# Reordered SGU v-chunk evacuation, first norm spread moved into the last v chunk, and deferred square sums at the end of the first MLP

A Trainium2 kernel in raw Bass, reviewed for correctness before it was run.

## The reference

~~~python
import math
import jax
import jax.numpy as jnp
from jax import lax
import numpy as np
D_MODEL = 1024
BATCH = 1
SEQ = 512
DEPTH = 2
DEC_BATCH = 1
DEC_SEQ = 64
PAST_LEN = 1024
CHUNK = 64
N_MIXERS = 2
N_A = (DEPTH + 1) // 2
N_B = DEPTH // 2
SGU_CHUNK = 128
D_SGU = 2 * D_MODEL
SGU_GROUP_DIM = 128
SGU_GROUPS = D_SGU // SGU_GROUP_DIM
N_HEADS = 16
Q_LORA = 384
KV_LORA = 256
NOPE_DIM = 64
ROPE_DIM = 32
V_DIM = 64
QK_DIM = NOPE_DIM + ROPE_DIM
ATTN_SCALE = 1.0 / math.sqrt(QK_DIM)
ROPE_BASE = 10000.0
Q_BLOCK = 128
D_FF = 4 * D_MODEL
EPS = 1e-6
NEG_INF = -1e30
kernel_name = 'streaming_sgu_mla_hybrid_step'
def rms_norm(x, g):
    xf = x.astype(jnp.float32)
    y = xf * lax.rsqrt(jnp.mean(xf * xf, axis=-1, keepdims=True) + EPS)
    return (y * g.astype(jnp.float32)).astype(x.dtype)
def rope(x, pos):
    half = ROPE_DIM // 2
    inv = ROPE_BASE ** (-jnp.arange(half, dtype=jnp.float32) / half)
    ang = pos.astype(jnp.float32)[:, None] * inv[None, :]
    ang = ang.reshape((ang.shape[0],) + (1,) * (x.ndim - 3) + (half,))
    cos, sin = jnp.cos(ang), jnp.sin(ang)
    xf = x.astype(jnp.float32)
    x1, x2 = xf[..., :half], xf[..., half:]
    return jnp.concatenate([x1 * cos - x2 * sin, x1 * sin + x2 * cos], axis=-1).astype(x.dtype)
def chunk_causal_mask(n):
    c = jnp.arange(n) // CHUNK
    return c[:, None] >= c[None, :]
def sgu_mixer(h, w_in, norm_g, w_s, b_s, w_out, rows):
    B, S, _ = h.shape
    z = jax.nn.gelu(h @ w_in, approximate=False)
    u, v = jnp.split(z, 2, axis=-1)
    v = rms_norm(v, norm_g)
    ws = w_s[:, :rows, :rows] * chunk_causal_mask(rows).astype(w_s.dtype)[None]
    vg = v.reshape(B, S // rows, rows, SGU_GROUPS, SGU_GROUP_DIM)
    mixed = jnp.einsum('gij,bcjgd->bcigd', ws, vg) + b_s[:, :rows].T[None, None, :, :, None]
    y = u * mixed.reshape(B, S, D_SGU)
    return y @ w_out, v
def mla_project(h, pos, w_in, q_norm_g, kv_norm_g, w_uq, q_nope_g, q_rope_g, k_rope_g):
    B, S, _ = h.shape
    a = h @ w_in
    c_q, c_kv, k_r = jnp.split(a, [Q_LORA, Q_LORA + KV_LORA], axis=-1)
    c_q = rms_norm(c_q, q_norm_g)
    c_kv = rms_norm(c_kv, kv_norm_g)
    k_r = rope(rms_norm(k_r, k_rope_g), pos)
    q = (c_q @ w_uq).reshape(B, S, N_HEADS, QK_DIM)
    q_nope = rms_norm(q[..., :NOPE_DIM], q_nope_g)
    q_rope = rope(rms_norm(q[..., NOPE_DIM:], q_rope_g), pos)
    return q_nope, q_rope, c_kv, k_r
def mla_expand(c_kv, w_ukv, k_nope_g):
    B, S, _ = c_kv.shape
    kv = (c_kv @ w_ukv).reshape(B, S, N_HEADS, NOPE_DIM + V_DIM)
    k_nope = rms_norm(kv[..., :NOPE_DIM], k_nope_g)
    return k_nope, kv[..., NOPE_DIM:]
def mla_attend(q_nope, q_rope, k_nope, k_rope, v, mask):
    s = (jnp.einsum('bqhd,bkhd->bhqk', q_nope, k_nope, preferred_element_type=jnp.float32)
         + jnp.einsum('bqhr,bkr->bhqk', q_rope, k_rope, preferred_element_type=jnp.float32)) * ATTN_SCALE
    if mask is not None:
        s = jnp.where(mask, s, NEG_INF)
    p = jax.nn.softmax(s, axis=-1).astype(v.dtype)
    return jnp.einsum('bhqk,bkhd->bqhd', p, v)
def mla_prompt_attention(q_nope, q_rope, k_nope, k_rope, v):
    B, S = q_nope.shape[:2]
    nq = S // Q_BLOCK
    qn_b = q_nope.reshape(B, nq, Q_BLOCK, N_HEADS, NOPE_DIM).transpose(1, 0, 2, 3, 4)
    qr_b = q_rope.reshape(B, nq, Q_BLOCK, N_HEADS, ROPE_DIM).transpose(1, 0, 2, 3, 4)
    k_chunk = jnp.arange(S) // CHUNK
    def one_block(args):
        bi, qn, qr = args
        q_chunk = (bi * Q_BLOCK + jnp.arange(Q_BLOCK)) // CHUNK
        mask = k_chunk[None, :] <= q_chunk[:, None]
        return mla_attend(qn, qr, k_nope, k_rope, v, mask[None, None])
    o = lax.map(one_block, (jnp.arange(nq), qn_b, qr_b))
    return o.transpose(1, 0, 2, 3, 4).reshape(B, S, N_HEADS * V_DIM)
def sqrelu_mlp(h, w_up, w_down):
    return jnp.square(jax.nn.relu(h @ w_up)) @ w_down
def setup_inputs(seed: int = 0) -> dict:
    key = jax.random.key(seed)
    ks = jax.random.split(key, 24)
    def nrm(k, shape, scale):
        return jax.random.normal(k, shape, jnp.float32) * scale
    def gain(k, shape):
        return 1.0 + 0.1 * jax.random.normal(k, shape, jnp.float32)
    return {
        'x_prompt': nrm(ks[0], (BATCH, SEQ, D_MODEL), 1.0),
        'x_sample': nrm(ks[1], (DEC_BATCH, DEC_SEQ, D_MODEL), 1.0),
        'cache_kv_latent': nrm(ks[2], (N_B, DEC_BATCH, PAST_LEN, KV_LORA), 1.0),
        'cache_k_rope': nrm(ks[3], (N_B, DEC_BATCH, PAST_LEN, ROPE_DIM), 1.0),
        'mix_norm_g': gain(ks[4], (DEPTH, D_MODEL)),
        'mlp_norm_g': gain(ks[5], (DEPTH, D_MODEL)),
        'sgu_w_in': nrm(ks[6], (N_A, D_MODEL, 2 * D_SGU), D_MODEL ** -0.5),
        'sgu_norm_g': gain(ks[7], (N_A, D_SGU)),
        'sgu_w_s': nrm(ks[8], (N_A, SGU_GROUPS, SGU_CHUNK, SGU_CHUNK), 0.5 * SGU_CHUNK ** -0.5),
        'sgu_b_s': gain(ks[9], (N_A, SGU_GROUPS, SGU_CHUNK)),
        'sgu_w_out': nrm(ks[10], (N_A, D_SGU, D_MODEL), D_SGU ** -0.5),
        'mla_w_in': nrm(ks[11], (N_B, D_MODEL, Q_LORA + KV_LORA + ROPE_DIM), D_MODEL ** -0.5),
        'mla_q_norm_g': gain(ks[12], (N_B, Q_LORA)),
        'mla_kv_norm_g': gain(ks[13], (N_B, KV_LORA)),
        'mla_w_uq': nrm(ks[14], (N_B, Q_LORA, N_HEADS * QK_DIM), Q_LORA ** -0.5),
        'mla_w_ukv': nrm(ks[15], (N_B, KV_LORA, N_HEADS * (NOPE_DIM + V_DIM)), KV_LORA ** -0.5),
        'mla_q_nope_g': gain(ks[16], (N_B, NOPE_DIM)),
        'mla_q_rope_g': gain(ks[17], (N_B, ROPE_DIM)),
        'mla_k_nope_g': gain(ks[18], (N_B, NOPE_DIM)),
        'mla_k_rope_g': gain(ks[19], (N_B, ROPE_DIM)),
        'mla_w_o': nrm(ks[20], (N_B, N_HEADS * V_DIM, D_MODEL), (N_HEADS * V_DIM) ** -0.5),
        'mlp_w_up': nrm(ks[21], (DEPTH, D_MODEL, D_FF), D_MODEL ** -0.5),
        'mlp_w_down': nrm(ks[22], (DEPTH, D_FF, D_MODEL), D_FF ** -0.5),
    }
def reference(x_prompt, x_sample, cache_kv_latent, cache_k_rope, mix_norm_g, mlp_norm_g,
              sgu_w_in, sgu_norm_g, sgu_w_s, sgu_b_s, sgu_w_out,
              mla_w_in, mla_q_norm_g, mla_kv_norm_g, mla_w_uq, mla_w_ukv,
              mla_q_nope_g, mla_q_rope_g, mla_k_nope_g, mla_k_rope_g, mla_w_o,
              mlp_w_up, mlp_w_down):
    n_prompt = x_prompt.shape[1]
    n_new = x_sample.shape[1]
    pos_prompt = jnp.arange(n_prompt)
    pos_sample = PAST_LEN + jnp.arange(n_new)
    xp, xs = x_prompt, x_sample
    lat_p, kr_p, lat_s, kr_s, sgu_v_s = [], [], [], [], []
    for i in range(DEPTH):
        j = i // N_MIXERS
        hp = rms_norm(xp, mix_norm_g[i])
        hs = rms_norm(xs, mix_norm_g[i])
        if i % N_MIXERS == 0:
            sgu_w = (sgu_w_in[j], sgu_norm_g[j], sgu_w_s[j], sgu_b_s[j], sgu_w_out[j])
            mp, _ = sgu_mixer(hp, *sgu_w, SGU_CHUNK)
            ms, v_new = sgu_mixer(hs, *sgu_w, n_new)
            sgu_v_s.append(v_new)
        else:
            proj = (mla_w_in[j], mla_q_norm_g[j], mla_kv_norm_g[j], mla_w_uq[j],
                    mla_q_nope_g[j], mla_q_rope_g[j], mla_k_rope_g[j])
            qn, qr, c, kr = mla_project(hp, pos_prompt, *proj)
            kn, v = mla_expand(c, mla_w_ukv[j], mla_k_nope_g[j])
            mp = mla_prompt_attention(qn, qr, kn, kr, v) @ mla_w_o[j]
            lat_p.append(c)
            kr_p.append(kr)
            qn, qr, c, kr = mla_project(hs, pos_sample, *proj)
            c_all = jnp.concatenate([cache_kv_latent[j], c], axis=1)
            kr_all = jnp.concatenate([cache_k_rope[j], kr], axis=1)
            kn, v = mla_expand(c_all, mla_w_ukv[j], mla_k_nope_g[j])
            o = mla_attend(qn, qr, kn, kr_all, v, None)
            ms = o.reshape(o.shape[0], n_new, N_HEADS * V_DIM) @ mla_w_o[j]
            lat_s.append(c)
            kr_s.append(kr)
        xp = xp + mp
        xs = xs + ms
        xp = xp + sqrelu_mlp(rms_norm(xp, mlp_norm_g[i]), mlp_w_up[i], mlp_w_down[i])
        xs = xs + sqrelu_mlp(rms_norm(xs, mlp_norm_g[i]), mlp_w_up[i], mlp_w_down[i])
    new_kv_latent_prompt = jnp.stack(lat_p)
    new_k_rope_prompt = jnp.stack(kr_p)
    new_kv_latent_sample = jnp.stack(lat_s)
    new_k_rope_sample = jnp.stack(kr_s)
    new_sgu_v_sample = jnp.stack(sgu_v_s)
    return (xp, xs, new_kv_latent_prompt, new_k_rope_prompt, new_kv_latent_sample, new_k_rope_sample, new_sgu_v_sample)
_drawn_inputs = setup_inputs
def setup_inputs(seed=0):
    import zlib
    import numpy as np
    out = dict(_drawn_inputs(seed))
    spreads = {}
    factors = {'cache_k_rope': 3.539,
     'mla_q_norm_g': 8.0,
     'mla_q_nope_g': 8.0,
     'mla_q_rope_g': 8.0,
     'mla_k_nope_g': 8.0}
    for name, (base, spread) in spreads.items():
        noise = np.random.default_rng([zlib.crc32(name.encode()), seed]).standard_normal(out[name].shape)
        drawn = base * np.exp(spread * noise) if base else spread * noise
        out[name] = jnp.asarray(drawn.astype(out[name].dtype))
    for name, factor in factors.items():
        out[name] = (out[name] * factor).astype(out[name].dtype)
    return out
~~~

## The kernel before

This version passed the check below.

Parts that the change does not touch are left out, as marked.

~~~python
from contextlib import ExitStack
import numpy as np
import concourse.bass as bass
from concourse import mybir
F32 = mybir.dt.float32
F32R = mybir.dt.float32r
ALU = mybir.AluOpType
ACT = mybir.ActivationFunctionType
AX_X = mybir.AxisListType.X
P = 128
D = 1024
KD = D // P
SEQ, DEC, PAST = 512, 64, 1024
T = SEQ + DEC
TH = T // 2
NT = 5
ROWS = [P] * 4 + [DEC]
CHUNK = 64
DS = 2 * D
GROUPS = DS // P
DFF = 4 * D
HEADS, NOPE, ROPE, VD = 16, 64, 32, 64
QK = NOPE + ROPE
QL, KL = 384, 256
KEYS = SEQ + PAST + DEC
KT_N = 13
SKEYS = PAST + DEC
EPS = 1e-6
MASKED = -1e30
SCALE = 1.0 / float(QK) ** 0.5
HG = 4
NG = HEADS // HG
UNIT = 1024
SLOTS = 4
SCRATCH = 26112
U_V = 0
U_SGU = 16
U_MLP0 = 48
U_IN = 112
U_GRP = 120
U_O = 136
U_MLP1 = 144
UNITS = 208
ORDER8 = (0, 4, 1, 5, 2, 6, 3, 7)
PAIRS = 4
PRODUCTS = 7
QUARTER = 8 + PAIRS * PRODUCTS
POOL_LOW, DVE_LOW = (1, 2, 3, 5, 6), (0, 4)
Q_LOW = 4 + PAIRS * len(POOL_LOW) + 4
Q_CAST = 4 + PAIRS * PRODUCTS + 4
Q_DVE_LOW = PAIRS * len(DVE_LOW)
Q_HID = 3 * PAIRS
# ... lines 53 to 57 left out
D_IN = D_MLP0 + 4 * QUARTER
D_GRP, D_O, D_MLP1 = D_IN + 8, D_IN + 24, D_IN + 32
L_MLP0 = U_MLP0 + 4
L_IN = L_MLP0 + 4 * Q_LOW - 4
L_GRP, L_O, L_MLP1 = L_IN + 8, L_IN + 24, L_IN + 36
PROMPT = [("prompt", h, b) for h in range(HG) for b in range(4)]
ITEMS = PROMPT[:3] + [("sample", 0, 0), ("sample", 1, 0)] + PROMPT[3:]
NI = len(ITEMS)
SAMPLE_ITEM = 3
PIECES = []
# ... lines 68 to 72 left out
NP = len(PIECES)
EVEN_PIECES = (NP + 1) // 2
RING = 3
SCORE_BANK, PIECE_BANK, OUT_BANK = 0, 3, 6
OUTS = [("prompt", 0), ("sample", 0), ("prompt", 1), ("prompt", 2), ("sample", 1), ("prompt", 3)]
NO = len(OUTS)
# ... lines 79 to 104 left out
ORDER = attention_order()
ACT_ORDER = []
# ... lines 107 to 129 left out
SCORE_PLAN = score_banks()
def build_trunk(nc, xt, gains, stream, ws, bs, sgu_gcol, sgu_grow, cache_ct, cache_krt, lat_g, q_nope_g,
                q_rope_g, k_nope_g, rope_cs, mask_rows, out_x, out_kv, out_kr, out_v):
    with ExitStack() as ctx:
        sem_of = lambda name: ctx.enter_context(nc.semaphore(name))
# ... lines 135 to 140 left out
        cursor[0] = (base0 + 31) // 32 * 32
        def place(name, shape, dt, at):
            return nc.alloc_sbuf_tensor_at(name, shape, dt, offset=at)
        def new(name, shape, dt=F32):
# ... lines 145 to 156 left out
        LAT = QL + KL + ROPE
# ... lines 158 to 186 left out
            assert bump[0] <= r_at + SCRATCH, name
            return place(name, shape, dt, at)
        rms_bc = scratch("rms_bc", [P, T])
        sq_sum = scratch("sq_sum", [P, T])
        act_t = scratch("act_t", [P, 2, T])
        mixed = scratch("mixed", [P, T])
        diag = scratch("diag", [P, NT, P])
        v_out = scratch("v_out", [DEC, DS])
        junk = scratch("junk", [P, 512])
        bump[0] = r_at
        q_tok = scratch("q_tok", [P, NT, HG, QK])
        rope_a = scratch("rope_a", [P, NT, HG, ROPE])
        rope_b = scratch("rope_b", [P, NT, HG, ROPE])
        k_sq = scratch("k_sq", [P, 2, HG * NOPE])
        q_sq = scratch("q_sq", [P, 2, HG * QK])
        k_norm = scratch("k_norm", [P, 3, HG, NOPE])
        bump[0] = r_at
        probs = scratch("probs", [P, RING, SEQ])
        probs_s = scratch("probs_s", [P, 2, SKEYS])
# ... lines 206 to 235 left out
        ps = ctx.enter_context(nc.psum_tensor("ps", [P, 8, 512], F32))
# ... lines 237 to 332 left out
        TILE_BANKS = (2, 0)
        STAT = 7
        SETUPS = 7
        CONSTS = 6
        FILL = 6
        WARM, WARM_BANK = 16, 2
        S1_BANK, S2_BANK = 7, 3
        def halves(a):
            return a.rearrange("p (n c) -> p n c", n=2)
        def tile_psum(slot):
            b = TILE_BANKS[slot]
            return ps[:, b:b + 2, 0:TH]
        def cols(t):
            return slice(t * P, t * P + ROWS[t])
        def bank_of(chunk, t):
            return t - 3 if t >= 3 else 2 + 3 * (chunk % 2) + t
        def block_of(w, b):
            return w[:, b // 2, (b % 2) * 512:(b % 2) * 512 + 512]
        def factor(i, b):
            top, low = 2 * i % SLOTS, 2 * i % SLOTS + 1
            return (ps[:, S1_BANK, :], raw[:, top, 0:512], raw[:, top, 512:UNIT], w_sum[:, i % 2, :], second_sum(i),
                    raw[:, low, 512:UNIT], raw[:, low, 0:512])[b]
        def second_sum(i):
            return ps[:, S2_BANK, :] if i else w_sum[:, 2, :]
# ... lines 357 to 382 left out
        def latent_target(L):
# ... lines 384 to 386 left out
            return cT_hi, cT_lo, (t * P if t < 4 else SEQ + PAST)
        def take_piece(eng, copy, p, g, piece_set):
            item, tiles = PIECES[p]
            w = len(tiles) * P
            eng.wait_ge(piece_turned, g * NP + (p + 1))
            if p >= RING:
                eng.wait_ge(pv_done, g * NP + (p - RING + 1))
            copy(turned[:, p % RING, 0:w], ps[:, PIECE_BANK + p % RING, 0:w]).then_inc(piece_set, 1)
        def piece_set(p):
            return piece_odd if p % 2 else piece_even
# ... lines 397 to 425 left out
        def _(pool):
# ... lines 427 to 438 left out
            def split(u, n, i, first=False, done_shift=0, high_shift=0):
# ... lines 440 to 444 left out
                pool.wait_ge(raw_loaded[u], 16 if first else loads)
                nc.gpsimd.tensor_scalar(w_hi[:, u, :], raw[:, u, :], 1.0, 0.0, ALU.mult, ALU.add).then_inc(split_hi, 1)
                pool.wait_ge(split_hi, n + (high_shift + 1))
                nc.gpsimd.tensor_tensor(w_lo[:, u, :], raw[:, u, :], w_hi[:, u, :].bitcast(F32),
# ... lines 449 to 451 left out
            LATER = dict(done_shift=D_IN - U_IN, high_shift=-(U_IN - U_MLP0))
# ... lines 453 to 488 left out
            with pool.Fori(0, NG, 1) as g:
# ... lines 490 to 497 left out
                for steps, tiles, rows in ((8, slice(0, 4), P), (11, slice(4, 5), DEC)):
                    rope_products(tiles, rows)
                    pool.wait_ge(q_step, g * 11 + steps)
                    nc.gpsimd.tensor_tensor(q_tok[0:rows, tiles, :, NOPE:QK], rope_a[0:rows, tiles],
                                            rope_b[0:rows, tiles], ALU.add).then_inc(q_ready, 1)
                for u in range(SLOTS):
                    split(u, g * SLOTS + (U_GRP + SLOTS + u), g + (U_GRP + SLOTS) // SLOTS, **LATER)
# ... lines 505 to 511 left out
        def _(pe):
# ... lines 513 to 533 left out
            H = (h_hi, h_lo)
            HID = (hid_hi, hid_lo)
            def norm_sums(s):
                if s == 0:
                    pe.wait_ge(first_sq_added, 2 * KD)
                else:
                    pe.wait_ge(sq_added, 9 * s + 1)
                for t in range(NT):
                    last = nc.tensor.matmul(ps[0:ROWS[t], STAT, t:t + 1], sq_sum[:, cols(t)], ones[:, 0:1],
                                            start=True, stop=True)
                last.then_inc(stat_summed, 1)
            def norm_spread(n):
                pe.wait_ge(diag_set, n + 1)
                for t in range(NT):
                    r = ROWS[t]
                    out = ps[:, 5, t * P:(t + 1) * P] if t < 4 else ps[:, 6, 0:DEC]
                    last = nc.tensor.matmul(out, ones[0:r, :], diag[0:r, t, 0:r], start=True, stop=True)
                last.then_inc(rms_spread, 1)
            def packed(out, k, r_hi, r_lo, first, last):
                nc.tensor.matmul(out, h_pair[:, k, :], r_hi, start=first, stop=False, skip_group_check=True)
                return nc.tensor.matmul(out[0:DEC], h_hi[:, k, SEQ:T], r_lo, start=False, stop=last,
                                        skip_group_check=True)
            def token_chunk(chunk, parity, first_unit, width, between=None, h_count=None, tiles=None,
                            halves_apart=False, pack=False):
                for j in range(4):
                    pe.wait_ge(split_lo, first_unit + j + 1)
                    if h_count:
                        pe.wait_ge(h_ready, h_count + 2 * j + 2)
                    for t in range(NT):
                        if j == 0:
                            pe.wait_ge(tok_read, chunk * 5 + t + (1 if t < 3 else 6))
                            if tiles is not None and t in (0, 3):
                                pe.wait_ge(tile_read, tiles + (1 if t == 0 else 2))
                        for k2 in range(2):
                            k = j + 4 * k2 if halves_apart else 2 * j + k2
                            if h_count == 0 and t == 0:
                                pe.wait_ge(h_ready, k + 1)
                            w = slice(k2 * 512, k2 * 512 + width)
                            if pack and t == NT - 1:
                                last = packed(ps[:, bank_of(parity, t), 0:width], k, w_hi[:, j, w], w_lo[:, j, w],
# ... lines 574 to 580 left out
                    if between and j in between:
                        between[j]()
            pe.sem_inc(tile_read, 2)
            pe.sem_inc(tok_read, 10)
            pe.sem_inc(mix_read, 4)
            pe.wait_ge(ones_set, 1)
            for _ in range(WARM):
                nc.tensor.matmul(ps[:, WARM_BANK, 0:P], ones[:], ones[:], start=True, stop=True)
            token_chunk(0, 0, 0, 512, h_count=0,
                        between={2: lambda: norm_sums(0), 3: lambda: norm_spread(0)})
            pe.wait_ge(var_set, 2)
            pe.wait_ge(rms_bc_set, 2)
            pe.wait_ge(pair_set, 2)
            for c in range(1, 4):
                token_chunk(c, c % 2, 4 * c, 512, pack=True)
            with pe.Fori(0, 2, 1) as half:
                pe.reg_mov(filled, half * 48 + 48)
                pe.wait_ge(set_up, SETUPS)
                pe.wait_ge(half_loaded, filled)
                with pe.Fori(0, 2, 1) as i:
                    for u in range(4):
                        f = half * 16 + i * 4 + u
                        g = half * 8 + i * 4 + u
                        m = i * 4 + u
                        feature_tile(u, f, f + U_SGU, H, h_ready, KD)
                        pe.wait_ge(tok_read, 10 + 20)
                        pe.wait_ge(vn_ready, g * 2 + 2)
                        pe.wait_ge(mix_read, g * 2 + 2)
# ... lines 609 to 632 left out
            def mlp(f0, l0, dve_l0, b0, h_count, s, spread_n):
                def up(q, j):
                    return j % 4, q * QUARTER + (f0 + j), q * Q_LOW + (l0 - 4 + j)
                def down(q):
                    with pe.Fori(0, 2, 1) as i2:
                        for par in range(2):
                            X, Y, Z = (4, 5, 6) if par == 0 else (0, 1, 2)
# ... lines 640 to 908 left out
        def _(dve):
            def norm_stats(s):
                dve.wait_ge(stat_summed, s + 1)
                nc.vector.tensor_scalar(var_tok[:, 0:4], ps[:, STAT, 0:4], 1.0 / D, EPS, ALU.mult,
                                        ALU.add).then_inc(var_set, 1)
                nc.vector.tensor_scalar(var_tok[0:DEC, 4:5], ps[0:DEC, STAT, 4:5], 1.0 / D, EPS, ALU.mult,
                                        ALU.add).then_inc(var_set, 1)
                dve.wait_ge(var_set, 2 * s + 2)
                nc.vector.reciprocal(inv_tok[:], var_tok[:]).then_inc(inv_set, 1)
# ... lines 918 to 924 left out
            def fold_samples(n, out, bank):
                width = out.shape[1]
                dve.wait_ge(fold_set, n + 1)
                nc.vector.tensor_tensor(out, ps[0:DEC, bank, 0:width], mixed[0:DEC, 0:width], ALU.add).then_inc(folded, 1)
            def clear_sums():
                nc.vector.memset(sq_sum[:], 0.0).then_inc(sq_added, 1)
            def low_part(m, s, nth=None):
                nth = m if nth is None else nth
                dve.wait_ge(h_hi_set, nth + (8 * s + 1))
                xm, hm, lm = x[:, ds(m, 1), :], h_hi[:, ds(m, 1), :], h_lo[:, ds(m, 1), :]
                nc.vector.scalar_tensor_tensor(out=lm, in0=xm, scalar=gains_sb[:, s, ds(m, 1)],
                                               in1=hm.bitcast(F32), op0=ALU.mult,
                                               op1=ALU.subtract).then_inc(h_ready, 1)
            def add_square(m, slot, s, nth=None):
                nth = m if nth is None else nth
                dve.wait_ge(x_sq, nth + (8 * s - 7))
                dve.wait_ge(sq_added, nth + (9 * s - 7))
                nc.vector.tensor_tensor(sq_sum[:], sq_sum[:], act_t[:, slot, :], ALU.add).then_inc(sq_added, 1)
            def next_operand(m, slot, s, nth=None):
                low_part(m, s, nth)
                add_square(m, slot, s, nth)
            def add_to_x(u, m, f, n):
                dve.wait_ge(unit_done, n + 1)
                dve.wait_ge(tile_read, f + 2)
                xm = x[:, ds(m, 1), :].rearrange("p o (n c) -> p (o n) c", n=2)
                nc.vector.tensor_tensor(xm, tile_psum(u % 2), xm, ALU.add).then_inc(tile_read, 1)
            nc.vector.memset(ws_sb[CHUNK:P, :, 0:CHUNK], 0.0).then_inc(set_up, 1)
            clear_sums()
# ... lines 953 to 955 left out
            for n in range(2 * KD):
# ... lines 957 to 960 left out
                else:
                    dve.wait_ge(sq_added, 1)
                nc.vector.tensor_tensor(half, ps[:, 5 + n % 3, 0:TH], half, ALU.add).then_inc(first_sq_added, 1)
            dve.wait_ge(set_up, SETUPS)
            dve.wait_ge(ident_set, 1)
# ... lines 966 to 972 left out
            dve.wait_ge(rms_v_step, 1)
            nc.vector.tensor_scalar(ss_v1[:], ss_v1[:], 1.0 / DS, EPS, ALU.mult, ALU.add).then_inc(rms_v_step, 1)
            dve.wait_ge(rms_v_step, 2)
            nc.vector.reciprocal(ss_v1[:], ss_v1[:]).then_inc(rms_v_step, 1)
            dve.wait_ge(rms_v_set, 1)
            dve.wait_ge(rms_bc_set, 2)
            def norm_v(g, slot):
                for tiles, r in ((slice(0, 4), P), (slice(4, 5), DEC)):
                    n = tiles.stop - tiles.start
# ... lines 982 to 984 left out
            def gate(half):
                dve.wait_ge(half_loaded, half * 48 + 48)
                with dve.Fori(0, 2, 1) as i:
                    for u in range(4):
# ... lines 989 to 1004 left out
                        nc.vector.scalar_tensor_tensor(
                            out=mixed[:, 0:SEQ].rearrange("p (c i) -> p c i", c=4),
                            in0=ps[:, b, :].rearrange("p (c i) -> p c i", c=4), scalar=sgu_g[:, ds(g, 1)],
                            in1=bias.broadcast_to([P, 4, P]), op0=ALU.mult, op1=ALU.add).then_inc(mix_read, 1)
                        nc.vector.scalar_tensor_tensor(
                            out=mixed[:, SEQ:T].unsqueeze(1), in0=ps[:, b + 1:b + 2, 0:DEC],
                            scalar=sgu_g[:, ds(g, 1)], in1=bias[:, :, 0:DEC], op0=ALU.mult,
                            op1=ALU.add).then_inc(mix_read, 1)
                        dve.wait_ge(u_set, g + 1)
                        dve.wait_ge(mix_read, g * 2 + 6)
                        nc.vector.tensor_tensor(mixed[:], mixed[:], act_t[:, slot, :], ALU.mult).then_inc(y_set, 1)
                        dve.wait_ge(hid_hi_set, g + 1)
                        nc.vector.tensor_tensor(hid_lo[:, ds(m, 1), :], mixed[:].unsqueeze(1),
# ... lines 1018 to 1034 left out
            def mlp(f0, d0, unit0, l0, dve_l0, cast0, sum0, t0, b0, sq0, s, spread_n, last_s):
                norm_stats(s)
                norm_diagonal(s)
                dve.wait_ge(rms_bc_set, 2 * spread_n + 2)
                def add_weights(q, i, n):
                    top, low = 2 * i % SLOTS, 2 * i % SLOTS + 1
# ... lines 1041 to 1044 left out
                    if n == 0:
                        dve.wait_ge(lifted, q * PAIRS + (sum0 // 4 + i + 1))
                        nc.vector.tensor_tensor(s1, s1, a22, ALU.add).then_inc(w_sum_set, 1)
                    elif n == 1:
                        dve.wait_ge(raw_loaded[top], q * 64 + loads_of(unit0 + 8 + 2 * i))
# ... lines 1050 to 1069 left out
                def up(q):
                    for j in range(8):
# ... lines 1072 to 1074 left out
                        nc.vector.scalar_tensor_tensor(
                            out=hb[:, 1 + 2 * second:3 + 2 * second, :], in0=tile_psum(j % 2), scalar=0.0,
                            in1=halves(rms_bc[:]), op0=ALU.max, op1=ALU.mult).then_inc(tile_read, 1)
                        dve.wait_ge(hid_sq, q * 8 + (sq0 + j + 1))
                        if not second:
# ... lines 1080 to 1105 left out
                def down(q, next_s=None):
                    for i in range(PAIRS):
                        X, Y, Z = (4, 5, 6) if i % 2 == 0 else (0, 1, 2)
                        p0 = q * QUARTER + (d0 + 8 + PRODUCTS * i)
                        e0 = q * QUARTER + (f0 + 8 + PRODUCTS * i + 2)
                        def add(p, m, cols, bank):
                            dve.wait_ge(unit_done, p0 + (p + 1))
                            dve.wait_ge(tile_read, e0 + p)
                            nc.vector.tensor_tensor(x[:, m, cols], ps[:, bank, 0:TH], x[:, m, cols],
                                                    ALU.add).then_inc(tile_read, 1)
                        def begin_sums(n):
                            if i + 2 < PAIRS:
# ... lines 1118 to 1123 left out
                            clear_sums()
                        add(0, i + 4, second, Z)
                        if i == 0:
                            low_operand(q, PAIRS - 1, 2, slice(4, 7), slice(5, 8))
                        end_sums(2)
                        add(1, i, first, X)
                        if i + 1 < PAIRS:
                            low_block(q, i + 1, DVE_LOW[0])
                        if next_s is not None and i:
                            next_operand(i + 3, 1, next_s, 2 * i - 1)
                        add(2, i, first, Y)
                        end_sums(3)
                        add(3, i, second, Z)
                        add(4, i, second, X)
                        begin_sums(0)
                        add(5, i + 4, first, Y)
                        if next_s is not None:
                            next_operand(i, 0, next_s, 2 * i)
                        if i + 1 < PAIRS:
                            low_block(q, i + 1, DVE_LOW[1])
                        begin_sums(1)
                        dve.wait_ge(unit_done, p0 + 7)
                        dve.wait_ge(tile_read, e0 + 6)
                        nc.vector.tensor_tensor(halves(x[:, i + 4, :]),
                                                ps[:, X, 0:TH].unsqueeze(1).broadcast_to([P, 2, TH]),
                                                halves(x[:, i + 4, :]), ALU.add).then_inc(tile_read, 1)
                    if next_s is not None:
                        next_operand(7, 1, next_s, 7)
                with dve.Fori(0, 3, 1) as q:
                    up(q)
                    down(q)
                up(3)
                down(3, last_s)
            mlp(F_MLP0, D_MLP0, U_MLP0, L_MLP0, 0, 0, 0, 0, B_MLP0, 0, 1, 1, 2)
            dve.wait_ge(stored, 16)
            half = ROPE // 2
            nc.vector.memset(krr[:, :, 0:NOPE], 0.0).then_inc(krr_step, 1)
# ... lines 1161 to 1175 left out
            def norm_latents(which, steps, roots, sums_wanted):
                parts = [(0, QL), (QL, KL), (QL + KL, ROPE)]
                dve.wait_ge(ss_lat_set, sums_wanted)
                for w in which:
                    nc.vector.tensor_scalar(ss_lat[:, w, :], ss_lat[:, w, :], 1.0 / parts[w][1], EPS, ALU.mult,
                                            ALU.add).then_inc(lat_step, 1)
                dve.wait_ge(lat_step, steps + len(which))
                lo, hi = which[0], which[-1] + 1
# ... lines 1184 to 1203 left out
            def rotate_rope_key():
# ... lines 1205 to 1214 left out
                for tiles, r in ((slice(0, 4), P), (slice(4, 5), DEC)):
                    nc.vector.tensor_tensor(krr[0:r, tiles, NOPE:QK], rope_a[0:r, tiles, 0, :],
                                            rope_b[0:r, tiles, 0, :], ALU.add).then_inc(krr_step, 1)
            norm_latents((0,), 0, 1, NT)
            split_latents(range(0, NT))
            norm_latents((1, 2), 2, 2, 3 * NT)
            def gather(pair, g):
# ... lines 1222 to 1226 left out
                nc.vector.tensor_tensor(hid_lo[:, ds(kt, 1), SEQ:T], sample,
                                        hid_hi[:, ds(kt, 1), SEQ:T].bitcast(F32), ALU.subtract).then_inc(hid_ready, 1)
            dve.wait_ge(gq_step, 5)
            def head_group(g, first):
# ... lines 1231 to 1241 left out
                def query_step(n):
                    if n == 0:
                        dve.wait_ge(q_step_d, g * 9 + 5)
                        nc.vector.tensor_tensor(ss_q2[:], ss_q[:, :, :, 0], ss_q[:, :, :, 1],
                                                ALU.add).then_inc(q_step_d, 1)
                    elif n == 1:
                        dve.wait_ge(q_step_d, g * 9 + 6)
                        nc.vector.tensor_scalar(ss_q[:, :, :, 0:2], ss_q2[:].unsqueeze(3).broadcast_to([P, NT, HG, 2]),
                                                1.0 / NOPE, EPS, ALU.mult, ALU.add).then_inc(q_step_d, 1)
                        nc.vector.tensor_scalar(ss_q[:, :, :, 2], ss_q[:, :, :, 2], 1.0 / ROPE, EPS, ALU.mult,
                                                ALU.add).then_inc(q_step_d, 1)
# ... lines 1253 to 1258 left out
                def norm_keys(j):
# ... lines 1260 to 1263 left out
                    nc.vector.tensor_tensor(
                        k_norm[0:r, j % 3], ps[0:r, key_bank(j), 0:HG * NOPE].rearrange("p (h c) -> p h c", h=HG),
                        inv_k[0:r, j % 2].unsqueeze(2).broadcast_to([r, HG, NOPE]), ALU.mult).then_inc(k_ready, 1)
                def take_queries(t):
                    r = ROWS[t]
# ... lines 1269 to 1290 left out
                def row_max(i, scores):
                    dve.wait_ge(scored, g * NI + (i + 1))
                    at = stat_of(i)
                    nc.vector.reduce_max(neg_max[:, at:at + 1], scores, AX_X, negate=True).then_inc(max_set, 1)
                for step, n in ORDER:
                    if step == "score":
# ... lines 1297 to 1338 left out
        def _(act):
# ... lines 1340 to 1346 left out
            def copy_low_half(bank, width):
                nc.scalar.copy(mixed[0:DEC, 0:width], ps[DEC:2 * DEC, bank, 0:width]).then_inc(fold_set, 1)
            def load_half(half):
                at = slice(8 * half, 8 * half + 8)
                act.dma_start(ws_sb[0:CHUNK, :, :], ws[0:CHUNK, at, :]).then_inc(half_loaded, 16)
                act.dma_start(ws_sb[CHUNK:P, :, CHUNK:P], ws[CHUNK:P, at, CHUNK:P]).then_inc(half_loaded, 16)
                act.dma_start(b_bc[:], bs[at, :].partition_broadcast(P)).then_inc(half_loaded, 16)
            def operand(m, s):
                nc.scalar.activation(h_hi[:, ds(m, 1), :], x[:, ds(m, 1), :], ACT.Copy,
                                     scale=gains_sb[:, s, ds(m, 1)]).then_inc(h_hi_set, 1)
            def square(m, slot):
                nc.scalar.activation(act_t[:, slot, :].unsqueeze(1), x[:, ds(m, 1), :], ACT.Square).then_inc(x_sq, 1)
            def operand_and_square(m, slot, s):
                operand(m, s)
                square(m, slot)
            def norm_root(s):
                act.wait_ge(inv_set, s + 1)
                nc.scalar.activation(rms_tok[:], inv_tok[:], ACT.Sqrt).then_inc(rms_set, 1)
            def norm_take(n):
                act.wait_ge(rms_spread, n + 1)
                nc.scalar.copy(rms_bc[:, 0:SEQ], ps[:, 5, :]).then_inc(rms_bc_set, 1)
                nc.scalar.copy(rms_bc[:, SEQ:T], ps[:, 6, 0:DEC]).then_inc(rms_bc_set, 1)
            act.wait_ge(gains_loaded, 16)
            for k in range(KD):
                act.wait_ge(x_loaded[k], 16)
                operand(k, 0)
            for n in range(2 * KD):
                if n >= 3:
                    act.wait_ge(first_sq_added, n - 2)
                nc.scalar.activation(ps[:, 5 + n % 3, 0:TH], x[:, n // 2, n % 2 * TH:n % 2 * TH + TH],
                                     ACT.Square).then_inc(first_sq, 1)
            for dst, src in ((sgu_g[:], sgu_gcol),
                             (v_out[:], sgu_grow.partition_broadcast(DEC)),
                             (gq_row[:], q_rope_g.partition_broadcast(P)),
                             (gq_col[0:NOPE, :], q_nope_g), (gk_col[0:NOPE, :], k_nope_g),
                             (cs_sb[:], rope_cs)):
                act.dma_start(dst, src).then_inc(const_loaded, 16)
            load_half(0)
            act.wait_ge(h_hi_set, KD)
            nc.scalar.copy(h_pair[:, :, 0:DEC], h_hi[:, :, SEQ:T]).then_inc(pair_set, 1)
            act.wait_ge(h_ready, KD)
            nc.scalar.copy(h_pair[:, :, DEC:2 * DEC], h_lo[:, :, SEQ:T]).then_inc(pair_set, 1)
            norm_root(0)
            norm_take(0)
            act.wait_ge(rms_set, 1)
            act.wait_ge(set_up, SETUPS)
            for c in range(4):
                parity = c % 2
                for t in range(NT):
                    r = ROWS[t]
                    if t < NT - 1:
                        act.wait_ge(tok_done, c * 4 + (t + 1))
                    else:
                        act.wait_ge(unit_done, c * 4 + 4)
                    vc = v[0:r, t, c * 512:(c + 1) * 512]
                    packed = c > 0 and t == NT - 1
                    if packed:
                        copy_low_half(bank_of(parity, t), 512)
                        act.wait_ge(folded, c)
                    nc.scalar.activation(vc, vc if packed else ps[0:r, bank_of(parity, t), :], ACT.Gelu,
                                         scale=rms_tok[0:r, t:t + 1]).then_inc(tok_read, 1)
                    act.wait_ge(tok_read, c * 5 + (10 + t + 1))
                    nc.scalar.activation(junk[0:r, :], vc, ACT.Square,
                                         accum_out=ss_v[0:r, t, c:c + 1]).then_inc(ss_v_set, 1)
            act.wait_ge(rms_v_step, 3)
            nc.scalar.activation(rms_v[:], ss_v1[:], ACT.Sqrt).then_inc(rms_v_set, 1)
            def gate(half):
                with act.Fori(0, 2, 1) as i:
                    for u in range(4):
                        m = i * 4 + u
                        g = i * 4 + (half * 8 + u)
                        act.wait_ge(tile_read, i * 4 + (half * 16 + u + 3))
                        nc.scalar.activation(act_t[:, u % 2, :], act_t[:, u % 2, :], ACT.Gelu).then_inc(u_set, 1)
                        act.wait_ge(y_set, g + 1)
                        nc.scalar.copy(hid_hi[:, ds(m, 1), :], mixed[:].unsqueeze(1)).then_inc(hid_hi_set, 1)
            def operands(s, f0):
                with act.Fori(0, 2, 1) as i:
# ... lines 1424 to 1430 left out
            act.wait_ge(v_out_set, 1)
            act.dma_start(out_v, v_out[:]).then_inc(stored, 16)
            gate(1)
            operands(1, 24)
            def mlp(f0, d0, unit0, dve_l0, cast0, sum0, t0, b0, sq0, s, spread_n, last_s):
                norm_root(s)
                norm_take(spread_n)
                def cast_unit(q, j):
                    u = j % SLOTS
                    act.wait_ge(raw_loaded[u], q * 64 + loads_of(unit0 + j))
                    nc.scalar.copy(w_hi[:, u, :], raw[:, u, :]).then_inc(w_cast, 1)
                def cast_block(q, i, b):
                    at = q * (4 * PAIRS) + (sum0 + 4 * i)
                    if b in (0, 3, 4, 6):
                        act.wait_ge(w_sum_set, at + {0: 2, 3: 3, 4: 4, 6: 4}[b])
                    else:
                        act.wait_ge(raw_loaded[2 * i % SLOTS + b // 5], q * 64 + loads_of(unit0 + 8 + 2 * i))
                    nc.scalar.copy(block_of(w_hi, b), factor(i, b)).then_inc(w_cast, 1)
                def lift(q, i):
                    slot = 2 * i % SLOTS + 1
                    act.wait_ge(raw_loaded[slot], q * 64 + loads_of(unit0 + 8 + 2 * i))
                    if i:
                        act.wait_ge(low_set, q * Q_DVE_LOW + (dve_l0 + len(DVE_LOW) * (i - 1) + 1))
                    nc.scalar.copy(ps[:, S1_BANK, :], raw[:, slot, 0:512]).then_inc(lifted, 1)
                def cast_operand(i, ops, tmp):
                    nc.scalar.copy(op_hi[:, ops, i, :], hb[:, tmp, :]).then_inc(hid_hi_set, 1)
                def up(q):
                    for j in range(8):
# ... lines 1459 to 1461 left out
                        part = hb[:, 1 + 2 * second:3 + 2 * second, :]
                        nc.scalar.activation(part, part, ACT.Square).then_inc(hid_sq, 1)
                        act.wait_ge(hid_sq, q * 8 + (sq0 + j + 1))
                        if not second:
# ... lines 1466 to 1478 left out
                def down(q, next_s, to_come):
                    for i in range(PAIRS):
# ... lines 1481 to 1487 left out
                                    lift(q, i + 2)
                            elif b in (1, 3, 5, 6) and to_come:
                                act.wait_ge(unit_done, p0 + (b + 1))
                                cast_unit(q, 16 + b // 2)
                            if next_s is not None and b == 4:
                                act.wait_ge(tile_read, e0 + 4)
                                operand_and_square(i, 0, next_s)
                        if next_s is not None:
                            act.wait_ge(tile_read, e0 + 6)
                            operand_and_square(i + 4, 1, next_s)
                        elif not to_come:
                            act.wait_ge(tile_read, e0 + 6)
                            for m in (i, i + 4):
                                act.dma_start(out_x[:, m, :], x[:, m, :]).then_inc(stored, 16)
                with act.Fori(0, 3, 1) as q:
                    up(q)
                    down(q, None, True)
                up(3)
                down(3, last_s, last_s is not None)
# ... lines 1507 to 1510 left out
            for k in range(2):
                nc.scalar.copy(cT_hi[:, k, SEQ:SEQ + PAST], cache_raw[:, k, :]).then_inc(cache_hi, 1)
            norm_root(2)
            act.wait_ge(rms_set, 3)
# ... lines 1515 to 1525 left out
            for c in range(2):
                at, width = (0, QL) if c == 0 else (QL, KL + ROPE)
                for t in range(NT):
# ... lines 1529 to 1533 left out
                    nc.scalar.activation(lat[0:r, t, at:at + width], ps[0:r, bank_of(c, t), 0:width], ACT.Copy,
                                         scale=rms_tok[0:r, t:t + 1]).then_inc(tok_read, 1)
                    act.wait_ge(tok_read, 30 + 5 * c + t + 1)
                    for w in ((0,), (1, 2))[c]:
                        a, n = parts[w]
# ... lines 1539 to 1547 left out
            act.dma_start(kT[NOPE:QK, :, SEQ:SEQ + PAST],
                          cache_krt.unsqueeze(1).broadcast_to([ROPE, HG, PAST])).then_inc(rows_loaded, 16)
            act.dma_start(kT[QK:QK + 1, :, 0:SEQ], mask_rows[0:1]).then_inc(rows_loaded, 16)
            act.dma_start(qT[QK:QK + 1, :, 0:SEQ], mask_rows[1:2]).then_inc(rows_loaded, 16)
            def take_rope_key():
# ... lines 1553 to 1560 left out
                act.dma_start(out_kv[0:SEQ, :].rearrange("(t p) c -> p t c", p=P),
                              lat[:, 0:4, QL:QL + KL]).then_inc(stored, 16)
                act.dma_start(out_kv[SEQ:T, :], lat[0:DEC, 4, QL:QL + KL]).then_inc(stored, 16)
                act.dma_start(out_kr[0:SEQ, :].rearrange("(t p) c -> p t c", p=P),
                              krr[:, 0:4, NOPE:QK]).then_inc(stored, 16)
                act.dma_start(out_kr[SEQ:T, :], krr[0:DEC, 4, NOPE:QK]).then_inc(stored, 16)
            def gather(pair, g):
                kt = g * 2 + pair
                prompt, sample = gather_psum(pair)
                act.wait_ge(stored, 16 * 5)
                act.wait_ge(o_gathered, g * 4 + (2 * pair + 2))
                nc.scalar.copy(hid_hi[:, ds(kt, 1), 0:SEQ], prompt)
                nc.scalar.copy(hid_hi[:, ds(kt, 1), SEQ:T], sample).then_inc(hid_hi_set, 1)
            def head_group(g, first):
                if first:
# ... lines 1576 to 1578 left out
                for t in range(NT):
# ... lines 1580 to 1584 left out
                    if t >= 2:
                        act.wait_ge(q_step_d, g * 9 + (t - 1))
                    nc.scalar.activation(q_sq[0:r, t % 2, :], ps[0:r, q_bank(t), 0:HG * QK], ACT.Square).then_inc(q_sq_set, 1)
                    nc.scalar.copy(q_tok[0:r, t].rearrange("p h c -> p (h c)"),
                                   ps[0:r, q_bank(t), 0:HG * QK]).then_inc(q_read, 1)
# ... lines 1590 to 1710 left out
def kernel(**inputs):
# ... lines 1712 to 1737 left out
    for name, value in arrays.items():
        arrays[name] = value = np.ascontiguousarray(value)
        args[name] = nc.dram_tensor(name, value.shape, mybir.dt.from_np(value.dtype), kind="ExternalInput").ap()
    for name, shape in outs.items():
        args[name] = nc.dram_tensor(name, shape, F32, kind="ExternalOutput").ap()
# ... lines 1743 to 1749 left out
~~~

## The change

The change takes waiting out of the critical path around two of the normalisations. The first RMS spread moves from the end of v chunk 0 into v chunk 3, in banks 3 and 4 once chunk 2 has been read, so that the Scalar engine can start its Gelu work earlier. The Scalar engine takes tiles 3 and 4 of each chunk first because their banks are shared by consecutive chunks, and it touches Gelu once in advance. At the end of the first MLP, three of the squares for the next norm go to a buffer laid over the stored `v_out`, so the Vector engine can add them after its residual work.

~~~diff
--- before.py
+++ after.py
@@ -192,8 +192,9 @@
         mixed = scratch("mixed", [P, T])
         diag = scratch("diag", [P, NT, P])
         v_out = scratch("v_out", [DEC, DS])
         junk = scratch("junk", [P, 512])
+        late_sq = place("late_sq", [P, 3, T], F32, bump[0] - 4 * 512 - 4 * DS)
         bump[0] = r_at
         q_tok = scratch("q_tok", [P, NT, HG, QK])
         rope_a = scratch("rope_a", [P, NT, HG, ROPE])
         rope_b = scratch("rope_b", [P, NT, HG, ROPE])
@@ -343,8 +344,12 @@
             b = TILE_BANKS[slot]
             return ps[:, b:b + 2, 0:TH]
         def cols(t):
             return slice(t * P, t * P + ROWS[t])
+        def spread_banks(n):
+            return (3, 4) if n == 0 else (5, 6)
+        def v_place(t):
+            return t - 3 if t >= 3 else t + 2
         def bank_of(chunk, t):
             return t - 3 if t >= 3 else 2 + 3 * (chunk % 2) + t
         def block_of(w, b):
             return w[:, b // 2, (b % 2) * 512:(b % 2) * 512 + 512]
@@ -543,11 +548,12 @@
                                             start=True, stop=True)
                 last.then_inc(stat_summed, 1)
             def norm_spread(n):
                 pe.wait_ge(diag_set, n + 1)
+                a, b = spread_banks(n)
                 for t in range(NT):
                     r = ROWS[t]
-                    out = ps[:, 5, t * P:(t + 1) * P] if t < 4 else ps[:, 6, 0:DEC]
+                    out = ps[:, a, t * P:(t + 1) * P] if t < 4 else ps[:, b, 0:DEC]
                     last = nc.tensor.matmul(out, ones[0:r, :], diag[0:r, t, 0:r], start=True, stop=True)
                 last.then_inc(rms_spread, 1)
             def packed(out, k, r_hi, r_lo, first, last):
                 nc.tensor.matmul(out, h_pair[:, k, :], r_hi, start=first, stop=False, skip_group_check=True)
@@ -560,9 +566,12 @@
                     if h_count:
                         pe.wait_ge(h_ready, h_count + 2 * j + 2)
                     for t in range(NT):
                         if j == 0:
-                            pe.wait_ge(tok_read, chunk * 5 + t + (1 if t < 3 else 6))
+                            if chunk < 4:
+                                pe.wait_ge(tok_read, 5 * chunk + v_place(t) + (1 if t < 3 else 6))
+                            else:
+                                pe.wait_ge(tok_read, chunk * 5 + t + (1 if t < 3 else 6))
                             if tiles is not None and t in (0, 3):
                                 pe.wait_ge(tile_read, tiles + (1 if t == 0 else 2))
                         for k2 in range(2):
                             k = j + 4 * k2 if halves_apart else 2 * j + k2
@@ -586,14 +595,16 @@
             pe.wait_ge(ones_set, 1)
             for _ in range(WARM):
                 nc.tensor.matmul(ps[:, WARM_BANK, 0:P], ones[:], ones[:], start=True, stop=True)
             token_chunk(0, 0, 0, 512, h_count=0,
-                        between={2: lambda: norm_sums(0), 3: lambda: norm_spread(0)})
+                        between={2: lambda: norm_sums(0)})
             pe.wait_ge(var_set, 2)
-            pe.wait_ge(rms_bc_set, 2)
             pe.wait_ge(pair_set, 2)
+            def spread_first():
+                pe.wait_ge(tok_read, 10 + 15)
+                norm_spread(0)
             for c in range(1, 4):
-                token_chunk(c, c % 2, 4 * c, 512, pack=True)
+                token_chunk(c, c % 2, 4 * c, 512, pack=True, between={2: spread_first} if c == 3 else None)
             with pe.Fori(0, 2, 1) as half:
                 pe.reg_mov(filled, half * 48 + 48)
                 pe.wait_ge(set_up, SETUPS)
                 pe.wait_ge(half_loaded, filled)
@@ -939,8 +950,13 @@
                 nth = m if nth is None else nth
                 dve.wait_ge(x_sq, nth + (8 * s - 7))
                 dve.wait_ge(sq_added, nth + (9 * s - 7))
                 nc.vector.tensor_tensor(sq_sum[:], sq_sum[:], act_t[:, slot, :], ALU.add).then_inc(sq_added, 1)
+            def add_last_squares(s):
+                dve.wait_ge(x_sq, 8 * s)
+                for n, sq in enumerate((late_sq[:, 0, :], late_sq[:, 1, :], late_sq[:, 2, :], act_t[:, 1, :])):
+                    dve.wait_ge(sq_added, 9 * s - 7 + PAIRS + n)
+                    nc.vector.tensor_tensor(sq_sum[:], sq_sum[:], sq, ALU.add).then_inc(sq_added, 1)
             def next_operand(m, slot, s, nth=None):
                 low_part(m, s, nth)
                 add_square(m, slot, s, nth)
             def add_to_x(u, m, f, n):
@@ -1129,17 +1145,20 @@
                         add(1, i, first, X)
                         if i + 1 < PAIRS:
                             low_block(q, i + 1, DVE_LOW[0])
                         if next_s is not None and i:
-                            next_operand(i + 3, 1, next_s, 2 * i - 1)
+                            low_part(i + 3, next_s, 2 * i - 1)
                         add(2, i, first, Y)
                         end_sums(3)
                         add(3, i, second, Z)
                         add(4, i, second, X)
                         begin_sums(0)
                         add(5, i + 4, first, Y)
                         if next_s is not None:
-                            next_operand(i, 0, next_s, 2 * i)
+                            low_part(i, next_s, 2 * i)
+                            dve.wait_ge(x_sq, 2 * i + (8 * next_s - 7))
+                            dve.wait_ge(sq_added, i + (9 * next_s - 7))
+                            nc.vector.tensor_tensor(sq_sum[:], sq_sum[:], act_t[:, 0, :], ALU.add).then_inc(sq_added, 1)
                         if i + 1 < PAIRS:
                             low_block(q, i + 1, DVE_LOW[1])
                         begin_sums(1)
                         dve.wait_ge(unit_done, p0 + 7)
@@ -1147,9 +1166,10 @@
                         nc.vector.tensor_tensor(halves(x[:, i + 4, :]),
                                                 ps[:, X, 0:TH].unsqueeze(1).broadcast_to([P, 2, TH]),
                                                 halves(x[:, i + 4, :]), ALU.add).then_inc(tile_read, 1)
                     if next_s is not None:
-                        next_operand(7, 1, next_s, 7)
+                        low_part(7, next_s, 7)
+                        add_last_squares(next_s)
                 with dve.Fori(0, 3, 1) as q:
                     up(q)
                     down(q)
                 up(3)
@@ -1353,20 +1373,22 @@
                 act.dma_start(b_bc[:], bs[at, :].partition_broadcast(P)).then_inc(half_loaded, 16)
             def operand(m, s):
                 nc.scalar.activation(h_hi[:, ds(m, 1), :], x[:, ds(m, 1), :], ACT.Copy,
                                      scale=gains_sb[:, s, ds(m, 1)]).then_inc(h_hi_set, 1)
-            def square(m, slot):
-                nc.scalar.activation(act_t[:, slot, :].unsqueeze(1), x[:, ds(m, 1), :], ACT.Square).then_inc(x_sq, 1)
-            def operand_and_square(m, slot, s):
+            def square(m, slot, late=None):
+                to = act_t[:, slot, :] if late is None else late_sq[:, late, :]
+                nc.scalar.activation(to.unsqueeze(1), x[:, ds(m, 1), :], ACT.Square).then_inc(x_sq, 1)
+            def operand_and_square(m, slot, s, late=None):
                 operand(m, s)
-                square(m, slot)
+                square(m, slot, late)
             def norm_root(s):
                 act.wait_ge(inv_set, s + 1)
                 nc.scalar.activation(rms_tok[:], inv_tok[:], ACT.Sqrt).then_inc(rms_set, 1)
             def norm_take(n):
                 act.wait_ge(rms_spread, n + 1)
-                nc.scalar.copy(rms_bc[:, 0:SEQ], ps[:, 5, :]).then_inc(rms_bc_set, 1)
-                nc.scalar.copy(rms_bc[:, SEQ:T], ps[:, 6, 0:DEC]).then_inc(rms_bc_set, 1)
+                a, b = spread_banks(n)
+                nc.scalar.copy(rms_bc[:, 0:SEQ], ps[:, a, :]).then_inc(rms_bc_set, 1)
+                nc.scalar.copy(rms_bc[:, SEQ:T], ps[:, b, 0:DEC]).then_inc(rms_bc_set, 1)
             act.wait_ge(gains_loaded, 16)
             for k in range(KD):
                 act.wait_ge(x_loaded[k], 16)
                 operand(k, 0)
@@ -1386,14 +1408,16 @@
             nc.scalar.copy(h_pair[:, :, 0:DEC], h_hi[:, :, SEQ:T]).then_inc(pair_set, 1)
             act.wait_ge(h_ready, KD)
             nc.scalar.copy(h_pair[:, :, DEC:2 * DEC], h_lo[:, :, SEQ:T]).then_inc(pair_set, 1)
             norm_root(0)
-            norm_take(0)
             act.wait_ge(rms_set, 1)
+            nc.scalar.activation(junk[:, 1:2], rms_tok[:, 0:1], ACT.Gelu)
             act.wait_ge(set_up, SETUPS)
             for c in range(4):
                 parity = c % 2
-                for t in range(NT):
+                if c == 3:
+                    norm_take(0)
+                for t in (3, 4, 0, 1, 2):
                     r = ROWS[t]
                     if t < NT - 1:
                         act.wait_ge(tok_done, c * 4 + (t + 1))
                     else:
@@ -1404,9 +1428,9 @@
                         copy_low_half(bank_of(parity, t), 512)
                         act.wait_ge(folded, c)
                     nc.scalar.activation(vc, vc if packed else ps[0:r, bank_of(parity, t), :], ACT.Gelu,
                                          scale=rms_tok[0:r, t:t + 1]).then_inc(tok_read, 1)
-                    act.wait_ge(tok_read, c * 5 + (10 + t + 1))
+                    act.wait_ge(tok_read, c * 5 + (10 + v_place(t) + 1))
                     nc.scalar.activation(junk[0:r, :], vc, ACT.Square,
                                          accum_out=ss_v[0:r, t, c:c + 1]).then_inc(ss_v_set, 1)
             act.wait_ge(rms_v_step, 3)
             nc.scalar.activation(rms_v[:], ss_v1[:], ACT.Sqrt).then_inc(rms_v_set, 1)
@@ -1493,9 +1517,10 @@
                                 act.wait_ge(tile_read, e0 + 4)
                                 operand_and_square(i, 0, next_s)
                         if next_s is not None:
                             act.wait_ge(tile_read, e0 + 6)
-                            operand_and_square(i + 4, 1, next_s)
+                            act.wait_ge(stored, 16)
+                            operand_and_square(i + 4, 1, next_s, i if i + 1 < PAIRS else None)
                         elif not to_come:
                             act.wait_ge(tile_read, e0 + 6)
                             for m in (i, i + 4):
                                 act.dma_start(out_x[:, m, :], x[:, m, :]).then_inc(stored, 16)
~~~

## The check

The check is the build for the chip, then a run in the instruction-level simulator with its race detector on. The run must end, and the outputs must be finite and agree with the reference within bounds. The ways it can end:

A. it passes
B. a data race: two accesses to the same memory (SBUF, PSUM or DRAM) that nothing orders, a PSUM bank conflict among them
C. a semaphore race: a wait that different increments can meet, or an increment or clear that is not ordered with a wait and can change what the wait sees
D. deadlock or hang: instructions wait on each other for ever, whether the build finds the cycle, the simulator stops, or the run times out
E. NaN or inf turns up in an output or on the way
F. wrong values: finite, but they differ from the reference by more than the check allows
G. a read of memory that was never written or still holds another tile's data, or an access out of bounds
H. the build refuses the kernel: no space, an operand or instruction that the hardware rules do not allow, or a check of the builder such as low-precision accumulation
I. the chip stops the program with an error

## The review, before the run

**First spread and its banks (least trust).** `spread_banks(0)` is `(3, 4)`.
- PE writes both banks in `spread_first`, after chunk 3's j=2. The wait `tok_read, 10 + 15` means all 15 reads of chunks 0 to 2 are done, so the earlier contents of banks 3 and 4 are free.
- ACT reads them in `norm_take(0)` at the top of c=3, after `rms_spread` reaches 1. This direction is ordered.
- The next writer of bank 3 is the problem. After chunk 3's j=3, PE enters the SGU loop and calls `feature_tile(u, f, ...)` with u=0. By `TILE_BANKS = (2, 0)` and `ps[:, b:b + 2, 0:TH]`, this tile fills banks 2 and 3.

What holds that write until ACT has copied `ps[:, a, :]` with a=3? The old code had `pe.wait_ge(rms_bc_set, 2)`, which the change removes. The visible waits that remain do not cover it:
- `set_up` and `half_loaded` are met by early work. ACT itself waits for `set_up` before its chunk loop, and it issues the `half_loaded` DMAs before the copy.
- `tile_read` was primed with 2, and the gate's count f+3 for a read tile implies that f=0 needs no new increment.
- `split_lo` comes from Pool, which depends on loads and PE progress.
- `h_ready` was complete long before.
- `pe.wait_ge(tok_read, 10 + 20)` and `vn_ready` would order it, because `norm_take(0)` precedes chunk 3's `tok_read` increments. Both come after `feature_tile` for u=0.

In simulated time ACT probably finishes, since PE still has a whole j=3 pass to run. Nothing enforces that, and the copy and the matmul touch the same bank on all partitions. The Trainium skill's PSUM page asks for a semaphore guard by bank and quadrant for exactly such a pair. The body of `feature_tile` is not shown, so a wait there is the only way out.

Bank 4 is safe against later writers that come after `tok_read` 30.

**Tile order and `tok_read`.** `v_place` gives 0, 1, 2, 3, 4 for t = 3, 4, 0, 1, 2.
- For t<3 the previous user is chunk c-2: 10 + 5(c-2) + place + 1 = 5c + place + 1.
- For t≥3 the previous user is chunk c-1: 5c + place + 6.
- Both match the new waits. Chunk 1 needs 8 to 10 for t<3, which the primed 10 meets.
- Chunks 4 and 5 keep the old formula, and all 30 counts are present by then.

**Deadlock.** Spread needs chunk 2 read, and chunk 3's PE work needs only 18 to 22 counts. ACT's c=3 needs the spread, which comes before PE's j=3. There is no cycle.

**Banks 5 to 7 at chunk 1.** `first_sq_added` 16 and `var_set` 2 cover the squares and the STAT read, so dropping the `rms_bc_set` wait at that point is fine.

**`late_sq` placement.** The scratch offsets are `v_out` 14080 to 22272 and `junk` to 24320. `late_sq` starts at 14080 and takes 6912 bytes, so it lies inside `v_out`. `act.wait_ge(stored, 16)` covers the DMA out of `v_out`. Later users of the region (among them `k_sq`, `q_sq`, `k_norm`) follow `norm_root(2)` or run on DVE after the sums.

**Square counts for s=2.**
- `clear_sums` brings `sq_added` to 11. The in-loop adds wait for 11 to 14 and the last four for 15 to 18, ending at 19 = 9s+1, which is what `norm_sums` wants.
- `x_sq` 8s = 16 covers all eight squares.
- Slot 0 of `act_t` is rewritten only after a later DVE `add`, through `tile_read`. Slot 1 is written once.

**Early Gelu on `junk`.** It reads `rms_tok` after `rms_set` 1, only ACT writes `junk`, and each later Square into `junk` comes after ACT's wait on the `tok_read` of a later Gelu.

**Numerics.** The order of the square sum changes, which is harmless.

A 0.19, B 0.71, C 0.02, D 0.02, E 0.01, F 0.02, G 0.01, H 0.02, I 0.00

Forecast: B

## The result

The version failed with a data race.

~~~text
PsumBankConflict: PSUM bank conflict (core 0): PE WRITE(ps) and the earlier Activation READ(ps) both use PSUM bank 3, partitions 0-31, and nothing orders them: the earlier instruction is Activation instruction #78 and engine PE is only synchronized with Activation instructions through #76. Two engines may not access one 2048-byte PSUM bank within the same 32-partition quadrant at the same time, reads included and whether or not their bytes overlap (here partitions 0-127 on Activation and 0-127 on PE): the bank is one single-ported RAM per partition and the hardware does not arbitrate. On trn2 the NEFF runs to completion and NRT reports TRAINIUM_NC_ERROR_TYPE_PSUM_COLLISION (NRT_EXEC_COMPLETED_WITH_ERR, code 1004), a colliding read can return corrupted data and a colliding Activation or DVE write is mostly dropped; measured for every pairing of a PE write, an Activation read or write and a DVE read or write in one block, clean across quadrants and across banks. Order the two with a semaphore wait, or put them on different banks. (neuron-cc's scheduler fences such pairs, in a pass concourse does not run; Tile serializes the accesses to each PSUM bank.)
Prior Instruction I-10492 : ACT TensorCopy wait:S[rms_spread]>=1 out=[dt.float32@rms_bc_77_set:[[576, 128], [1, 512]]] in=[dt.float32@ps_set+1536:[[4096, 128], [1, 512]]]  update:S[rms_bc_set]++1
Current Instruction I-1765 :  PE Matmult out=[dt.float32@ps_set+1536:[[4096, 128], [1, 288]]] in=[dt.float32r@h_hi_50_set+288:[[4608, 128], [1, 288]], dt.float32r@w_hi_61_set:[[4096, 128], [1, 128]]] start_tensor_calc=True stop_tensor_calc=False tile_size=(128, 128) tile_position=(0, 0) 
  F
~~~

## The repair

A later version passed the same check. Against the failing version:

~~~diff
--- before.py
+++ after.py
@@ -598,18 +598,19 @@
             token_chunk(0, 0, 0, 512, h_count=0,
                         between={2: lambda: norm_sums(0)})
             pe.wait_ge(var_set, 2)
             pe.wait_ge(pair_set, 2)
             def spread_first():
                 pe.wait_ge(tok_read, 10 + 15)
                 norm_spread(0)
             for c in range(1, 4):
                 token_chunk(c, c % 2, 4 * c, 512, pack=True, between={2: spread_first} if c == 3 else None)
+            pe.wait_ge(rms_bc_set, 2)
             with pe.Fori(0, 2, 1) as half:
                 pe.reg_mov(filled, half * 48 + 48)
                 pe.wait_ge(set_up, SETUPS)
                 pe.wait_ge(half_loaded, filled)
                 with pe.Fori(0, 2, 1) as i:
                     for u in range(4):
                         f = half * 16 + i * 4 + u
                         g = half * 8 + i * 4 + u
                         m = i * 4 + u
~~~

## Why

**What collided.** The tool names two accesses to PSUM bank 3. One is the ACT copy in `norm_take(0)`, which waits for `rms_spread` to reach 1 and reads `ps_set+1536`. That offset is 3 × 512 elements, so it is bank 3 from column 0. The other is a PE matmul with output `ps_set+1536`, 288 columns wide, reading `h_hi_50_set+288` and `w_hi_61_set`. 288 is `TH`, so this is the second token half of a feature tile at k=0.

**How the change causes it.** `spread_banks(0)` puts the first spread in banks 3 and 4. `TILE_BANKS = (2, 0)` with `ps[:, b:b + 2, 0:TH]` puts the slot-0 feature tile in banks 2 and 3.

Before the change the spread used banks 5 and 6. There `pe.wait_ge(rms_bc_set, 2)` stood in front of chunk 1, whose `bank_of(1, t)` gives banks 5, 6 and 7 for t<3. The change moved the spread into chunk 3 and deleted that wait. The next writer of bank 3 became `feature_tile`, and nothing was put in front of it.

**PE's knowledge of ACT.** The highest printed PE wait on ACT progress before that tile is `pe.wait_ge(tok_read, 10 + 15)` in `spread_first`. Chunk 3's own waits ask only for 18 to 22. A count of 25 is met by the Gelu of chunk 2's last tile in ACT's order, t=2. After that Gelu come its Square into `junk` and then the copy from bank 3. That spacing fits the message, which says PE is synchronized through #76 and the copy is #78. The absolute numbers cannot be counted, because parts of the ACT program are left out.

The loop's later `pe.wait_ge(tok_read, 10 + 20)` would order the two, since the copy precedes chunk 3's reads. It stands after `feature_tile`, so only the first tile, u=0 of the first trip, is exposed. The body of `feature_tile` is not shown; that u=0 takes slot 0 is read from the message, whose output lies in bank 3 and whose weights start at offset 0 of `w_hi`.

**The repair.** One line, `pe.wait_ge(rms_bc_set, 2)`, goes back between the chunk loop and the SGU loop. `norm_take(0)` makes exactly two increments, one per copy, so a count of 2 shows that banks 3 and 4 have both been read. It is a real ordering and therefore a cure. It adds no cycle: the copies wait for `rms_spread` 1, which `spread_first` produces earlier in PE's order, and the PSUM tile reads that precede them on ACT are those `spread_first` has already waited for.

**What is unrelated.** The passing version keeps the changed tile order with `v_place`, the `late_sq` overlay, the regrouped square sums and the early Gelu. None of them plays a part in this message.

**Not settled.** Whether waiting for one increment would do for bank 3, or whether other spread banks would have avoided the wait, was not run. Nor does the evidence show whether the two instructions overlapped in time. The message reports only that no order exists.

## On a chip

It can do harm on a chip: the Trainium skill's PSUM page says the hardware does not arbitrate a PE write against an ACT read of the same bank and quadrant, so if the two overlap the run can end with status 1004 and the read can return wrong data, here the `rms_bc` factors. The code leaves PE's whole j=3 pass between the spread and the tile, so ACT may usually finish in time. Nothing enforces that, and no chip run is shown.

## The review in hindsight

The review was right, on both the letter and the place. The deciding step was to ask who writes bank 3 next after the spread: "By `TILE_BANKS = (2, 0)` and `ps[:, b:b + 2, 0:TH]`, this tile fills banks 2 and 3." It then went through the waits left in front of `feature_tile` one by one. It also noticed that `tok_read` 30 and `vn_ready` would order the pair but come one tile too late.

The tool's message confirms the part the review had to leave open, namely that the unseen body of `feature_tile` holds no wait that covers the copy. The review's remark on `split_lo`, that it "comes from Pool, which depends on loads and PE progress", was stated without a quoted line. The message bears out that no such wait ordered PE after the copy; it does not show what Pool waits for. The remaining sections, on counts, `late_sq` and deadlock, agree with the later version that passed with those parts unchanged.

## What to carry to other kernels

When a PSUM result moves to other banks or to a later point, list the next writer of the new banks and find the wait that holds it until the reader is done. A wait deleted at the old place may have to reappear in front of that next writer. A wait that stands after the write, even by one tile, orders nothing for it. Being likely to finish in time is not an order, and PSUM banks are not arbitrated between engines.
